# A change to a kernel

A Trainium2 kernel in raw Bass. Each change is traced through the code before it is run; then its result is given, and at the end why.

## The inputs

From the reference program:

~~~python
D_MODEL = 1024
BATCH = 1
SEQ = 256
DEPTH = 2
GRID_W = 64
HEAD_DIM = 128
ATTN_WIDTH = D_MODEL
N_HEADS = ATTN_WIDTH // HEAD_DIM
N_KV_HEADS = 2
GROUP = N_HEADS // N_KV_HEADS
KV_WIDTH = N_KV_HEADS * HEAD_DIM
Q_BLOCK = 128
ROPE_THETA = 10000.0
ROPE_HALF = HEAD_DIM // 2
POOL_WINDOWS = (2, 4, 8, 16)
N_POOL_GROUPS = 4
POOL_WIDTH = D_MODEL // 2
POOL_GROUP_DIM = POOL_WIDTH // N_POOL_GROUPS
IN_COLS = ATTN_WIDTH + 2 * KV_WIDTH + POOL_WIDTH + 2 * D_MODEL
N_PEER_HEADS = 8
PEER_QUERY_DIM = 512
SUBKEY_DIM = PEER_QUERY_DIM // 2
N_KEYS = 128
N_EXPERTS = N_KEYS * N_KEYS
PEER_TOPK = 16
TOKEN_BLOCK = 128
N_ADA = 6
EPS = 1e-6
CTX_LEN = 256
N_HEADS_2 = 16
HEAD_DIM_2 = D_MODEL // N_HEADS_2
D_FF = 2816
N_MIXERS = 2
NA_KH_MAX = 8
NA_KW = 16
NA_QC = 16
NA_KBW = 2 * NA_KW
CONV_W = 3
ROPE_BASE = 10000.0
N_MOD = 9
N_NA_LAYERS = (DEPTH + N_MIXERS - 1) // N_MIXERS
N_CONV_LAYERS = DEPTH // N_MIXERS
DN_ALPHA = (2.0 * DEPTH) ** 0.25
LN_EPS = 1e-6
def setup_inputs(seed=0):
    out = dict(first_inputs(seed))
    for name, value in second_inputs(seed + 1).items():
        if name != "x":
            out[name + "_2"] = value
    return out
def setup_inputs(seed=0):
    import zlib
    import numpy as np
    out = dict(_drawn_inputs(seed))
    spreads = {}
    factors = {'ada_b': 3.935,
     'norm_mix_w': 3.745,
     'q_norm_w': 8.0,
     'k_norm_w': 8.0,
     'pool_scale': 4.09,
     'norm_ffn_w': 2.795,
     'ctx_2': 200.0,
     'ada_b_2': 4.44,
     'na_rpb_2': 64.0,
     'c_ctx_2': 8.0}
    for name, (base, spread) in spreads.items():
        noise = np.random.default_rng([zlib.crc32(name.encode()), seed]).standard_normal(out[name].shape)
        drawn = base * np.exp(spread * noise) if base else spread * noise
        out[name] = jnp.asarray(drawn.astype(out[name].dtype))
    for name, factor in factors.items():
        out[name] = (out[name] * factor).astype(out[name].dtype)
    return out
~~~

## The kernel

This version passes the check below. Parts that the changes do not touch are left out, as marked.

~~~python
from collections import namedtuple
import numpy as np
import concourse.bass as bass
from concourse import mybir
from concourse.alu_op_type import AluOpType as ALU
F32 = mybir.dt.float32
F32R = mybir.dt.float32r
U32 = mybir.dt.uint32
ACT = mybir.ActivationFunctionType
AX = mybir.AxisListType
P = 128
D = 1024
KT = D // P
T = 256
TT = T // P
DEPTH = 2
GRID_W = 64
EPS = 1e-6
HEADS, KV_HEADS, HEAD_DIM = 8, 2, 128
# ... lines 20 to 23 left out
PEER_HEADS, TOPK, KEYS = 8, 16, 128
# ... lines 25 to 27 left out
FF_TILES = 22
ROWS = T // GRID_W
NA_KW = 16
# ... lines 31 to 35 left out
BATCH = 4
TURN_AT, GATES_FROM = 57, 60
EXP_AT = (26, 53)
# ... lines 39 to 44 stand in the diff
    def put(stage, units, name, columns):
        assert len(units) == len(columns), (stage, len(units), len(columns))
        for k, column in zip(units, columns):
            out[stage, k] = (name, column)
    def rows_of(js):
        return [4 + 3 * j for j in js]
    def beside_layer(l, name, columns):
        put(f"w_in.{l}", (2, 3, 4, 6, 7, 8, 10, 11, 12, 14, 16, 18, 20, 23, 25, 30), name, columns[0:16])
        put(f"pool_o.{l}", range(1, POOL_GROUPS), name, columns[16:19])
        put(f"attn_o.{l}", (2,), name, columns[19:20])
        put(f"w_out.{l}", (1, 3, 5, 6), name, columns[20:24])
# ... lines 56 to 66 stand in the diff
    put("kv_ctx", (0, 1, 2, 3, 5, 7, 9), "fold2", two[69:76])
    put("qkv", (0, 1, 2, 3, 5, 7, 9, 11, 15, 17, 19, 21), "fold2", two[76:88])
    put("ffn.0.1", rows_of(range(21)), "fold2", two[88:109])
    put("ffn.1.0", rows_of(range(21)), "fold2", two[109:130])
    put("conv_in", range(1, 13, 2), "fold2", two[130:136])
# ... lines 72 to 117 left out
    for name, units, split, source, groups in rows:
# ... lines 119 to 127 left out
    folded = [unit for unit in order if unit[0].startswith("fold")]
    place = {unit: q for q, unit in enumerate(order)}
    out, s, r, g = {}, 0, 0, 0
    for name, units, split, source, groups in rows:
        before = ROW_UNITS if name.startswith("w_in") else 0
# ... lines 133 to 137 left out
    spans = dict(zip(starts, zip(starts.values(), ends)))
# ... lines 139 to 161 left out
    at, out = 0, {}
# ... lines 163 to 169 left out
    at, out = 0, {}
# ... lines 171 to 174 left out
class Steps:
    def __init__(self):
        self.n = 0
    def one(self):
# ... lines 179 to 182 left out
        self.at = {}
    def __call__(self, name, k=1):
        self.at[name] = self.at.get(name, 0) + k
        return self.at[name]
def build(nc, ctx, stream, columns, tables, x_in, ctx_in, rpb, c_rows, norm_rows, head_rows, h_spill, c_spill, gate_spill, out):
    stages, order, place, spans, folded_units, fold_at, _ = plan()
    fold_after = folds_after()
# ... lines 190 to 192 left out
    def sb(name, shape, dt=F32):
        return ctx.enter_context(nc.sbuf_tensor(name, shape, dt))
# ... lines 195 to 200 stand in the diff
    wh = sb("wh", [P, 4, HALF], F32R)
    wl = sb("wl", [P, 4, HALF], F32R)
    side_at = -(-nc.sbuf_base // 32) * 32
    side = sb("side", [P, 3072])
    AP_ = side[:, 0:2 * T].rearrange("p (n w) -> p n w", w=T)
    AG = side[:, 2 * T:4 * T].rearrange("p (n w) -> p n w", w=T)
    HV = side[:, 2 * T:6 * T].rearrange("p (n w) -> p n w", w=T)
# ... lines 208 to 215 stand in the diff
    c_query = side[:, 0:D].rearrange("p (n w) -> p n w", w=D // 2)
    c_ffn = side[:, :].rearrange("p (n w) -> p n w", w=6 * T)[:, :, 4 * T:6 * T]
    arena_at = -(-nc.sbuf_base // 32) * 32
    arena = sb("arena", [P, T * KEYS])
    def in_arena(name, shape, at, dt):
        return nc.alloc_sbuf_tensor_at(name, shape, dt, offset=arena_at + 4 * at)
# ... lines 222 to 226 left out
    mod1 = sb("mod1", [P, DEPTH, 48])
    mod2 = sb("mod2", [P, 72 * DEPTH + 40])
    def second_mod(l, a, b, side=0):
        at = 72 * DEPTH if side else 72 * l
        return mod2[:, at + a:at + b]
    scale = sb("scale", [P, KT])
# ... lines 233 to 239 stand in the diff
    CHUNKS = [(tt, half) for half in range(2) for tt in range(TT)]
    def tokens_of(c):
        tt, half = CHUNKS[c]
        return XT[:, tt, HALF * half:HALF * (half + 1)]
# ... lines 244 to 250 stand in the diff
        return arena[:, at:at + n * w].rearrange("p (n w) -> p n w", w=w)
    def spread(view, n):
        return view.unsqueeze(1).broadcast_to([P, n, view.shape[-1]])
    def column(name, k=0, n=1):
        at = col_at[name][0]
        return cols[:, at + k:at + k + n]
    gates = arena[:, :].rearrange("p (t j) -> p t j", j=KEYS)
    PROJ, SQ, QW, ROT, ROPED, RMS = 0, 8192, 10752, 13312, 15872, 18432
# ... lines 259 to 272 left out
    QT, KTL, KTC, TMP, VNAT = 16384, 18432, 22528, 26624, 28672
# ... lines 274 to 288 left out
    TOKEN_HEADS = QK_HEADS * HEAD_DIM
    HEAD_WEIGHTS = PROJ + TT * TOKEN_HEADS
    COS_Q, SIN_Q, COS_K, SIN_K = (POOLX + T * n for n in range(4))
    SQUARE_SUMS, HEAD_ROOTS, HEAD_INVERSES = RMS, RMS + 32, RMS + 64
    def heads_of(at, tt, keys=False):
        first = at + tt * TOKEN_HEADS
# ... lines 295 to 299 left out
    cos2_q, sin2_q = A(TAB2 + 2 * T, T), A(TAB2 + 3 * T, T)
    swap2 = A(TAB2 + 4 * T, P)
# ... lines 302 to 309 stand in the diff
    def turned_tile(n, o):
        return banks[((0, 2, 1, 3), (0, 2, 1, 3), (0, 1, 6, 7), (0, 2, 1, 3))[n][o // 2]][:, (o % 2) * T:(o % 2 + 1) * T]
    def gate_row(half):
        return arena[:, GATE_ROW + HALF * half:GATE_ROW + HALF * (half + 1)]
    def norm_row(n, which, half):
        at = NORM_ROWS[n] + D * which + HALF * half
        return arena[:, at:at + HALF]
    raw_ready = [sem(f"raw_ready{i}") for i in range(4)]
    hi_ready = sem("hi_ready")
    lo_ready = sem("lo_ready")
    halves_free = sem("halves_free")
# ... lines 321 to 328 left out
    c_loaded = sem("c_loaded")
    rows_loaded = sem("rows_loaded")
# ... lines 331 to 336 stand in the diff
    folded = sem("folded")
    mod_ready = sem("mod_ready")
# ... lines 339 to 375 left out
    choices_turned = sem("choices_turned")
    choices_copied = sem("choices_copied")
# ... lines 378 to 383 stand in the diff
    ctx_staged = [sem(f"ctx_staged{i}") for i in range(2)]
    row_high = sem("row_high")
    row_ready = sem("row_ready")
    onehots_free = sem("onehots_free")
    gate_banks_free = sem("gate_banks_free")
# ... lines 389 to 421 left out
    out_ready = sem("out_ready")
    OPENED = 2
# ... lines 424 to 429 stand in the diff
    def batches_of(u):
        return [b for b in range(BATCHES) if GATES_FROM + b == u]
    CTX_FROM = 103
# ... lines 433 to 437 left out
    def sum_closed(engine, st, half):
        engine.wait_ge(halves_free, SLOTS + 2 * (st.s + st.units - 1) + half + 1)
    @block.sync
    def _(sp):
        seen = Seen()
        def released(q):
            name, k = order[q]
            if name in fold_at:
                return folded, folds_by(name, k)
            st = stages[name]
            return (lo_ready, 2 * (st.s + k) + 2) if st.split else (raw_used, st.r + k + 1)
        def load(q):
            name, k = order[q]
            source = fold_at[name] if name in fold_at else stages[name].source
            if q >= 4:
                sp.wait_ge(*released(q - 4))
            sp.dma_start(raw[:, q % 4, :], stream[source + k, :, :]).then_inc(raw_ready[q % 4], 16)
        sp.dma_start(c_kept[:, :, :], c_rows[0, :, :].rearrange("p (n w) -> p n w", w=D // 2)).then_inc(c_loaded, 16)
        for q in range(FIRST_FOLDS + 2):
            load(q)
        def load_h(l, j):
            sp.dma_start(HV[:, j % 4, :], h_spill[j, :, :]).then_inc(h_loaded[j % 4], 16)
# ... lines 460 to 492 stand in the diff
                if q >= 4:
                    sp.wait_ge(*released(q - 4))
                sp.dma_start(raw[:, q % 4, :], stream[st.source + k, :, :]).then_inc(raw_ready[q % 4], 16)
            rounds = (st.units - 4) // 4
            if rounds > 0:
                per = 8 if st.split else 4
                with sp.Fori(0, rounds) as i:
                    for b in range(4):
                        q = st.q + 4 + b
                        s, v = released(q - 4)
                        sp.wait_ge(s, v + per * i)
                        sp.dma_start(raw[:, q % 4:q % 4 + 1, :],
                                     stream[bass.ds(st.source + 4 + b + 4 * i, 1), :, :]
                                     .rearrange("a p n -> p a n")).then_inc(raw_ready[q % 4], 16)
            for k in range(4 + 4 * max(rounds, 0), st.units):
                q = st.q + k
                sp.wait_ge(*released(q - 4))
                sp.dma_start(raw[:, q % 4, :], stream[st.source + k, :, :]).then_inc(raw_ready[q % 4], 16)
        for c, (tt, half) in enumerate(CHUNKS):
            sp.wait_ge(out_ready, c + 1)
            sp.dma_start(out[:, tt, HALF * half:HALF * (half + 1)], tokens_of(c)).then_inc(stored, 16)
        sp.wait_ge(stored, 16 * len(CHUNKS))
    @block.gpsimd
    def _(pool):
# ... lines 517 to 520 left out
        pool.memset(mean_d[:, :], 1.0 / D).then_inc(constants_set, 1)
# ... lines 522 to 524 left out
        pool.wait_ge(folded, FIRST_FOLDS)
        for n in range(2):
            pool.dma_start(c_rows_at[:, n * D:(n + 1) * D], c_rows[1 + n, :, :]).then_inc(rows_loaded, 16)
        for l in range(DEPTH):
            if l:
# ... lines 530 to 537 stand in the diff
            pool.dma_start(A(HEAD_WEIGHTS, 2 * HEAD_DIM), head_rows[l, :, :]).then_inc(head_rows_loaded, 16)
            if l == 0:
# ... lines 540 to 554 stand in the diff
            if k >= 2:
                pool.wait_ge(xl_ready, made["ffn.0.0"] - KT + k - 1)
            pool.dma_start(HS[:, k % 2, :], ctx_in[:, k, :]).then_inc(ctx_staged[k % 2], 16)
        pool.wait_ge(xl_ready, made["ffn.0.0"])
        pool.wait_ge(gate_done, KEYS * DEPTH)
        pool.dma_start(c_ffn, c_spill[0, :, :].rearrange("p (n w) -> p n w", w=D // 2)).then_inc(ffn_c_loaded, 16)
        pool.wait_ge(space_free, DEPTH)
        pool.dma_start(tiles(CTX, KT), ctx_in).then_inc(tables_loaded, 16)
# ... lines 563 to 570 left out
        pool.tensor_scalar(tiles(CTX, KT), tiles(CTX, KT), ALPHA, None, ALU.mult).then_inc(view_ready, 1)
# ... lines 572 to 609 left out
    def _(act):
# ... lines 611 to 613 left out
        def hi(st, k, i=0, per=0):
            s, q = st.s + k, place[st.name, k]
            for half in range(2):
                if half == 0:
                    act.wait_ge(raw_ready[q % 4], 16 * (q // 4 + 1) + 4 * per * i)
                n = 2 * s + half
# ... lines 620 to 625 stand in the diff
            b = st.units if b is None else b
            def take(k, i, per):
                if evacuate is not None:
                    group_done(st, k, i, per)
                    bank = banks[OPENED + k] if opened and k < 2 else banks[4 + (st.g + k) % 2]
                    evacuate(k + per * i, bank, 2 + st.g + k + 1 + per * i)
            def step(k, i, per):
                hi(st, k + 1, i, per)
                take(k, i, per)
# ... lines 635 to 639 left out
            count = b - a - (b == st.units)
# ... lines 641 to 658 left out
        def to_arena(at, func=ACT.Copy, scale=1.0):
# ... lines 660 to 663 left out
        def pairs(st, nin, func, hooks=None, then=None, opened=False):
# ... lines 665 to 719 left out
        def operand(ks, source, shift=None, pair=first_pair):
# ... lines 721 to 731 left out
        def root(bank, dst):
            act.wait_ge(stat_ready, seen("stat_ready"))
            act.activation(dst, bank, ACT.Sqrt, bias=eps[:, 0:1]).then_inc(rms_ready, 1)
        def take_table(func):
            act.activation(small[:, UNREAD:UNREAD + 1], eps[:, 0:1], func)
        def token_root(bank, func, dst, updates=0):
# ... lines 738 to 741 left out
        def copy_sum(st):
            for half in range(2):
                sum_closed(act, st, half)
                act.activation(token_sums[:, 0, HALF * half:HALF * (half + 1)], banks[half][:, :],
                               ACT.Copy).then_inc(sum_copied[0], 1)
        act.wait_ge(c_loaded, 16)
        act.activation(c_kept[:, :, :], c_kept[:, :, :], ACT.Silu).then_inc(c_ready, 1)
# ... lines 749 to 753 left out
        for l in range(DEPTH):
            take_table(ACT.Sqrt)
            squares(X, SQ, *((x_done, "x_done") if l else (None, None)))
            root(banks[6][:, 0:T], rms)
# ... lines 758 to 763 stand in the diff
            product(st, None, 2, 8)
            def square_heads(tt, bank, at, n):
                act.activation(A(SQ + tt * TOKEN_HEADS + at, n), bank[:, 0:n], ACT.Square).then_inc(head_squares, 1)
            def root_heads(n, at, width):
                act.wait_ge(head_sums, 6 * l + n)
                act.activation(A(HEAD_ROOTS + at, width), A(SQUARE_SUMS + at, width), ACT.Sqrt, bias=eps[:, 0:1],
                               scale=1.0 / HEAD_DIM).then_inc(head_rms, 1)
            def normed_heads(tt, heads):
                for h in heads:
                    source = banks[6 + tt][:, (h - HEADS) * P:(h - HEADS + 1) * P] if h >= HEADS else \
                        banks[2 * tt + h // 4][:, (h % 4) * P:(h % 4 + 1) * P]
                    act.activation(A(PROJ + tt * TOKEN_HEADS + h * P, P), source, ACT.Copy,
                                   scale=head_column(HEAD_INVERSES, tt, h)).then_inc(heads_normed, 1)
# ... lines 777 to 819 left out
            def exps(h):
# ... lines 821 to 823 left out
                for qb in range(TT):
                    if hh >= 2:
                        act.wait_ge(transposed, hh - 1)
                    act.activation(A(PR + (h % 2) * 512 + qb * T, T), banks[HEAD_BANKS[h % 4]][:, qb * T:(qb + 1) * T],
                                   ACT.Exp, bias=small[:, o + 2 + qb:o + 3 + qb], scale=softmax_scale,
                                   accum_out=small[:, o + 4 + qb:o + 5 + qb]).then_inc(exp_done, 1)
# ... lines 830 to 835 left out
            for h in range(HEADS):
# ... lines 837 to 844 left out
                act.activation(XH[:, h, :], banks[2 + h % 2][:, 0:T], ACT.Copy).then_inc(xh_ready, 1)
# ... lines 846 to 850 left out
            def square_tile(k, bank, released):
                act.wait_ge(group_free, released)
# ... lines 853 to 859 left out
            U, V = stages[f"expert_u.{l}"], stages[f"expert_v.{l}"]
            for c in range(4):
                if c == 3:
                    hi(U, 0)
                for tt in range(TT):
                    if tt == 0:
                        act.wait_ge(route_scores, seen("route_scores"))
                    else:
# ... lines 868 to 881 stand in the diff
                    row_highs(0)
# ... lines 883 to 918 stand in the diff
            if l == 0:
                copy_sum(V)
            hi(stages["ffn.0.0" if l else "w_in.1"], 1)
        ctx_tiles, modul, rms = tiles(CTX, KT), tiles(TMP, KT), A(RMS2, T)
# ... lines 923 to 929 left out
        def order_gate(n):
            act.wait_ge(gate_loaded, 32 * (n + 1))
            act.activation(A(GATE_ROW, D).rearrange("p (k w) -> p k w", w=P),
                           A(GATE_SPREAD, D).rearrange("p (w k) -> p k w", k=KT), ACT.Copy).then_inc(gate_ready, 1)
        def token_statistics(n):
            for c in range(len(CHUNKS)):
                act.wait_ge(local_mean, len(CHUNKS) * n + c + 1)
                act.activation(A(SQUARED + HALF * c, HALF), tokens_of(c), ACT.Square, bias=stat(LOCAL + c),
                               accum_out=stat(SPREAD + c)).then_inc(spread_ready, 1)
            act.wait_ge(variance_ready, n + 1)
            act.activation(stat(DEVIATION, TT), stat(VARIANCE, TT), ACT.Sqrt, bias=eps[:, 0:1],
                           scale=1.0 / D).then_inc(deviation_ready, 1)
        def boundary(n):
            token_statistics(n)
            act.wait_ge(inverse_ready, n + 1)
            part = XT[:, 0, T:D]
# ... lines 946 to 979 left out
        st = stages["kv_ctx"]
# ... lines 981 to 993 left out
        product(st, None, 15, 16, then=stages["qkv"])
        values(st, 2)
        st = stages["qkv"]
        product(st, to_arena(QT), 0, 16)
        product(st, None, 16, 24, then=stages["na_o"])
        values(st, 0)
        before = DEPTH * HEADS
# ... lines 1001 to 1039 left out
        st = stages["conv_o"]
# ... lines 1041 to 1053 left out
    def _(dve):
        seen = Seen()
        steps = Steps()
        tt_op = dve.tensor_tensor
        MUL, ADD, SUB = ALU.mult, ALU.add, ALU.subtract
        def step(ins):
            ins.then_inc(dve_step, steps.one())
        def settle():
            dve.wait_ge(dve_step, steps.n)
        def lo(st, k, i=0, per=0):
            s, q = st.s + k, place[st.name, k]
            for half in range(2):
                n = 2 * s + half
# ... lines 1067 to 1093 stand in the diff
            b = st.units if b is None else b
            def take(k, i, per):
                if evacuate is not None:
                    group_done(st, k, i, per)
                    bank = banks[OPENED + k] if opened and k < 2 else banks[4 + (st.g + k) % 2]
                    evacuate(k + per * i, bank)
            def one(k, i, per):
# ... lines 1101 to 1107 left out
            count = b - a - (b == st.units)
# ... lines 1109 to 1119 left out
        def summed(at):
            def evacuate(k, bank):
                dve.wait_ge(parts_copied, seen("parts_copied"))
                part = arena[:, bass.ds(at + k * T, T)]
# ... lines 1124 to 1130 left out
        def pairs(st, nin, combine, hooks=None, then=None, opened=False):
# ... lines 1132 to 1198 left out
        def rest(ks, source, shift=None, pair=first_pair):
# ... lines 1200 to 1224 left out
        def scale_plus_one(dst, src, weight=None):
            step(dve.tensor_scalar(dst, src, 1.0, None, ADD))
            settle()
            if weight is not None:
                step(tt_op(dst, dst, weight, MUL))
                settle()
        def add_bias(l, which, a, b, sides=1):
            last = (f"fold1.{l}", b - 1) if which == 1 else ("fold2", 72 * l + b - 1)
            dve.wait_ge(folded, folds_by(*last))
            if which == 1:
                step(tt_op(mod1[:, l, a:b], mod1[:, l, a:b], column(f"ada_b.{l}", a, b - a), ADD))
            else:
                for side in range(sides):
                    view = second_mod(l, a, b, side)
                    step(tt_op(view, view, column(f"ada_b_2.{l}", a, b - a), ADD))
            settle()
# ... lines 1241 to 1255 left out
        def operand_coefficients(l, base, side, weight, bias=None):
# ... lines 1257 to 1267 left out
        def context_factors():
            operand_coefficients(0, 0, 1, None)
        X_ = X[:, :, :]
        for l in range(DEPTH):
# ... lines 1272 to 1452 left out
            for h in range(HEADS):
# ... lines 1454 to 1458 left out
                tt_op(XL[:, h, :], banks[2 + h % 2][:, 0:T], XH[:, h, :].bitcast(F32), SUB).then_inc(xl_ready, 1)
            dve.wait_ge(pool_gated, 4 * (l + 1))
            def gate_attention(k, bank):
                tt_op(A(ATTNO + k * T, T), bank[:, 0:T], A(PROJ + (16 + k) * T, T), MUL).then_inc(group_free, 1)
# ... lines 1463 to 1465 left out
                tt_op(modul[:, k, :], A(ATTNO + k * T, T), A(PROJ + (24 + k) * T, T), ADD).then_inc(m_ready, 1)
# ... lines 1467 to 1472 left out
            scale_plus_one(scale[:, :], mod1[:, l, 32:40], column(f"norm_ffn.{l}", 0, KT))
            invert(A(RMS, T))
            operand(X_, modul, factor, shift2, A(RMS, T))
            product(stages[f"query.{l}"], summed(QUERY), opened=True)
# ... lines 1477 to 1485 stand in the diff
                scores = tiles(SCORES + tt * LISTS * KEYS, LISTS, KEYS)
                repl = tiles(REPL, LISTS, KEYS)
                vals, idxf = tiles(VALS, LISTS, TOPK), tiles(IDXF, LISTS, TOPK)
# ... lines 1489 to 1596 left out
            while fed[0] <= TURN_AT + 2:
                feed()
            for tt in range(TT):
                tokens = slice(tt * P, (tt + 1) * P)
# ... lines 1601 to 1606 stand in the diff
            def batch(view):
# ... lines 1608 to 1639 stand in the diff
            row_lows(0)
            gated(1)
# ... lines 1642 to 1658 stand in the diff
                    staged = HS[:, k % 2, :]
                    dve.tensor_scalar(staged, staged, coef[:, 0, k:k + 1], coef[:, 1, k:k + 1], MUL, ADD)\
                       .then_inc(m_ready, 1)
                k = ctx_tile_at(j, 2) if l else None
                if k is not None:
                    dve.wait_ge(xh_ready, seen("xh_ready"))
                    tt_op(XL[:, k, :], HS[:, k % 2, :], XH[:, k, :].bitcast(F32), SUB).then_inc(xl_ready, 1)
# ... lines 1666 to 1686 left out
        def centre(view, tile_wise=True):
# ... lines 1688 to 1746 left out
        st = stages["kv_ctx"]
# ... lines 1748 to 1763 left out
        st = stages["qkv"]
# ... lines 1765 to 1783 left out
        before = DEPTH * HEADS
# ... lines 1785 to 1827 left out
            def gated(c):
                tt, half = CHUNKS[c]
                if tt == 0:
                    dve.wait_ge(first_tokens, 2 * n + half + 1)
                else:
                    sum_closed(dve, st, half)
                step(tt_op(A(GATED + HALF * c, HALF), banks[2 * tt + half][:, :], gate_row(half), MUL))
                at["gated", c] = steps.n
# ... lines 1836 to 1923 left out
        def ffn(name, l, which, n, then, after=None):
# ... lines 1925 to 1943 left out
        st = stages["conv_in"]
        cu, conv = tiles(CU, KT, T + 2), tiles(CT, KT)
        b_gate, c_gate, hv = tiles(CONV, KT), tiles(CONV + 8 * T, KT), tiles(CONV + 16 * T, KT)
        product(st, None, 0, 4, opened=True)
# ... lines 1948 to 2004 left out
        begun = [weighted_out(0)]
# ... lines 2006 to 2014 left out
    def _(pe):
# ... lines 2016 to 2073 left out
        def product(st, a=0, b=None, pair=first_pair, opened=False, merged=False):
# ... lines 2075 to 2113 left out
        def token_rows(st, k, i, per, j, first, final, by_tokens=False):
# ... lines 2115 to 2161 left out
        def pairs(st, nin, hooks=None, pair=first_pair, before_acc=None, opened=False):
# ... lines 2163 to 2231 left out
        for l in range(DEPTH):
# ... lines 2233 to 2324 left out
            pe.wait_ge(group_free, 2 + stages[f"query.{l}"].g + 32)
            for c in range(4):
                q = st.q + c
                pe.wait_ge(raw_ready[q % 4], 16 * (q // 4 + 1))
# ... lines 2329 to 2338 left out
            U, V = stages[f"expert_u.{l}"], stages[f"expert_v.{l}"]
            first = l * BATCHES
            def spread_choices(b):
# ... lines 2342 to 2351 stand in the diff
                tile(U, u, 0, 0, banks[4 + (U.g + u) % 2][:, 0:T], first_pair)
# ... lines 2353 to 2363 left out
            pe.wait_ge(gate_banks_free, 2 + BATCHES * (l + 1))
            def row(j, i=0, start=False, final=False):
                pe.wait_ge(row_ready, KEYS * l + j + 1 + 2 * i)
# ... lines 2367 to 2385 left out
        st = stages["kv_ctx"]
# ... lines 2387 to 2397 left out
        st = stages["qkv"]
# ... lines 2399 to 2415 left out
        before = DEPTH * HEADS
# ... lines 2417 to 2518 left out
    at, n = table_places()
    out = np.zeros((P, n), np.float32)
    def put(name, value):
        a, w = at[name]
        out[:, a:a + w] = value
# ... lines 2524 to 2557 left out
    first = np.clip(qc - NA_KW // 2, 0, GRID_W - NA_KW)
# ... lines 2559 to 2568 left out
    stream = np.empty((placed, P, UNIT), np.float32)
    def put(name, units):
        at = stages[name].source
        stream[at:at + len(units)] = units
# ... lines 2573 to 2601 left out
    at = stages["qkv"].source + 2 * KT
# ... lines 2603 to 2608 left out
    at, n = column_places()
    out = np.empty((P, n), np.float32)
    def put(name, v):
        a, w = at[name]
        out[:, a:a + w] = np.asarray(v).reshape(w, P).T
# ... lines 2614 to 2636 left out
def kernel(**inputs):
# ... lines 2638 to 2649 left out
    nc = bacc.Bacc("TRN2", target_bir_lowering=False, num_devices=1)
# ... lines 2651 to 2657 stand in the diff
    r = run_bass_kernel_spmd(nc, [arrays], core_ids=[0])
    y = r.results[0]["out_t"]
    return np.ascontiguousarray(y.transpose(1, 0, 2).reshape(T, D))[None]
~~~

## The check

Each version is built for the chip and then run in the instruction-level simulator with its race detector on. The run must end, and the outputs must be finite and agree with the reference within bounds. A version can fail by a data race, a semaphore race, a deadlock, NaN or inf, wrong values, a read of memory that it has not written, or a refusal by the build. The simulator fills memory that was never written with NaN and refuses most reads of bytes that still belong to an earlier tile. The race detector takes semaphore waits and drains, with what follows from them, as order. Queue order serves between TensorE's matmuls and transposes, except in the row-tile case below; on another engine it does not order a compute instruction's write after an earlier compute instruction's read, whatever the distance. It also counts as data races, when nothing orders them, two engines on one PSUM bank and 32-partition quadrant, reads included; two matmuls from different row tiles of one tiling mode into one bank and quadrant; and two Pool instructions in which different Q7 cores both read or both write the same 16 partitions, the cores being counted from each operand's start partition. A wait on an engine's compute instruction covers its earlier compute instructions. Most reads of SBUF or PSUM bytes last written under another tensor's name are refused, padding included.

## Change 1, to the kernel above

~~~diff
--- before.py
+++ after.py
@@ -39,6 +39,11 @@
 POOL_MIX_AFTER = 28
 UNIT = 1024
 HALF = UNIT // 2
+EARLY_COLUMNS = 7
+FOLDED_BESIDE_VALUES = (range(4, 119, 5), range(4, 88, 6))
+MIXED_FOLDS = [("fold2", n // 3) if n % 3 == 2 else ("fold1.1", n - n // 3) for n in range(21)] + \
+              [("fold1.1", 14), ("fold1.1", 15)]
+COEFFICIENTS_AT = (120, 92)
 Stage = namedtuple("Stage", "name units split source q s r g")
 def folds_after():
     out = {}
@@ -56,11 +61,13 @@
         put(f"query.{l}", range(3, 32, 4), name, columns[24:32])
     one = list(range(6 * KT))
     beside_layer(0, "fold1.0", one[16:48])
-    put("expert_u.0", range(66, 114, 3), "fold1.1", one[0:16])
     beside_layer(1, "fold1.1", one[16:48])
     two = list(range(DEPTH * 72))
     put("query.1", (5, 9, 13, 17, 21, 25, 29, 30), "fold2", two[40:48])
-    put("expert_u.1", range(64, 106, 2), "fold2", two[0:21])
+    place_of = dict(zip(FOLDED_BESIDE_VALUES[0], MIXED_FOLDS))
+    for k, (name, column) in place_of.items():
+        put("expert_v.0", (k,), name, [column])
+    put("expert_v.1", FOLDED_BESIDE_VALUES[1], "fold2", two[EARLY_COLUMNS:21])
     put("ffn.0.0", rows_of((2, 3, 4) + tuple(range(10, 21))), "fold2", two[21:35])
     put("ffn.0.0.x", rows_of(range(21)), "fold2", two[35:40] + two[48:64])
     put("ffn.0.0.x", [3 + 3 * j for j in (1, 2, 3, 4, 7)], "fold2", two[64:69])
@@ -195,6 +202,7 @@
     def sem(name):
         return ctx.enter_context(nc.semaphore(name))
     X = sb("X", [P, KT, T])
+    xhl_at = -(-nc.sbuf_base // 32) * 32
     XHL = sb("XHL", [P, KT, 2, T], F32R)
     XH, XL = XHL[:, :, 0, :], XHL[:, :, 1, :]
     raw = sb("raw", [P, 4, UNIT])
@@ -208,8 +216,7 @@
     AH = nc.alloc_sbuf_tensor_at("AH", [P, 2, T], F32R, offset=side_at + 4 * 6 * T)
     AL = nc.alloc_sbuf_tensor_at("AL", [P, 2, T], F32R, offset=side_at + 4 * 8 * T)
     HOT = BATCH * P
-    hot_j = side[:, 0:2 * HOT].rearrange("p (n w) -> p n w", w=HOT)
-    by_weight = side[:, 2 * HOT:4 * HOT].rearrange("p (n w) -> p n w", w=HOT)
+    hot_i = nc.alloc_sbuf_tensor_at("hot_i", [P, 2, HOT], F32R, offset=side_at)
     unweighted = side[:, 4 * HOT:5 * HOT]
     HS = side[:, 5 * HOT:5 * HOT + 2 * T].rearrange("p (n w) -> p n w", w=T)
     c_rows_at = side[:, 0:2 * D]
@@ -233,7 +240,13 @@
     coef = sb("coef", [P, 2, KT])
     view_coef = sb("view_coef", [P, 2, KT])
     routed = sb("routed", [P, 3, T])
+    c_kept_at = -(-nc.sbuf_base // 32) * 32
     c_kept = sb("c_kept", [P, 2, D // 2])
+    by_weight = [nc.alloc_sbuf_tensor_at(f"by_weight{n}", [P, BATCH, 2, P], F32R, offset=at)
+                 for n, at in enumerate((side_at + 4 * 2 * HOT, c_kept_at))]
+    c_experts, c_context, unread_experts = (
+        nc.alloc_sbuf_tensor_at(name, [P, 2, D // 2], F32, offset=xhl_at + 4 * 2 * T * k)
+        for name, k in (("c_experts", 6), ("c_context", 4), ("unread_experts", 2)))
     small = sb("small", [P, 64])
     UNREAD = 62
     XT = X[:, :, :].rearrange("p k t -> p (k t)").rearrange("p (n w) -> p n w", w=D)
@@ -244,7 +257,12 @@
     def stat(at, n=1):
         return small[:, at:at + n]
     TOTAL, LOCAL, SPREAD, APART, BETWEEN, MEAN, VARIANCE, DEVIATION, INVERSE, OFFSET = (0, 4, 8, 12, 14, 16, 18, 20, 22, 24)
-    banks = [ctx.enter_context(nc.psum_tensor(f"bank{i}", [P, 512], F32)) for i in range(8)]
+    bank = ctx.enter_context(nc.psum_tensor("bank", [P, 8, 512], F32))
+    banks = [bank[:, i, :] for i in range(8)]
+    weight_parts = (arena[:, T * KEYS - T:T * KEYS], routed[:, 2, :])
+    def gate_halves(b):
+        first = 2 * (b % 2)
+        return bank[:, first:first + 2, :].rearrange("p b (t n w) -> p (b t) n w", n=2, w=P)
     def A(at, n):
         return arena[:, at:at + n]
     def tiles(at, n, w=T):
@@ -302,8 +320,7 @@
     mask = A(TAB2 + 4 * T + P, GRID_W)
     TURN_BANKS = (0, 1, 2, 3, 6)
     SUMS = 30720
-    c_experts = tiles(SUMS + D, 2, D // 2)
-    unread_experts, unread_ffn = tiles(SUMS, 2, D // 2), tiles(QT, 2, D // 2)
+    unread_ffn = tiles(QT, 2, D // 2)
     token_sums = tiles(SUMS, TT, D)
     def turned_sum(o):
         return banks[(0, 2, 1, 3)[o // 2]][:, (o % 2) * T:(o % 2 + 1) * T]
@@ -331,6 +348,7 @@
     c_stored = sem("c_stored")
     query_c_loaded = sem("query_c_loaded")
     experts_c_loaded = sem("experts_c_loaded")
+    kept_c_loaded = sem("kept_c_loaded")
     context_c_loaded = sem("context_c_loaded")
     ffn_c_loaded = sem("ffn_c_loaded")
     c_ready = sem("c_ready")
@@ -378,6 +396,8 @@
     onehots_ready = sem("onehots_ready")
     unweighted_ready = sem("unweighted_ready")
     weighted_ready = sem("weighted_ready")
+    lows_weighted = sem("lows_weighted")
+    lows_copied = sem("lows_copied")
     h_stored = [sem(f"h_stored{i}") for i in range(2)]
     h_loaded = [sem(f"h_loaded{i}") for i in range(4)]
     gate_done = sem("gate_done")
@@ -424,6 +444,11 @@
     PAIR_BANKS, SWAP_BANKS = (4, 0), (0, 1, 2, 3, 6, 7, 6, 7)
     SLOTS = 4
     BATCHES = T // BATCH
+    WHOLE_UNITS = range(GATES_FROM + 2, GATES_FROM + BATCHES)
+    def weighed_by_vector(b):
+        return [(n, 1) for n in range(BATCH - 2 - b % 2, BATCH)]
+    def weighed_by_scalar(b):
+        return [(n, 0) for n in range(BATCH)] + [(n, 1) for n in range(BATCH - 2 - b % 2)]
     block = ctx.enter_context(nc.Block())
     def folds_by(name, k):
         return folded_units.index((name, k)) + 1
@@ -460,33 +485,25 @@
         def load_values(l):
             st = stages[f"expert_v.{l}"]
             sp.wait_ge(onehots_free, 2 + BATCHES * (l + 1))
-            for j in range(8):
+            at, end = spans[st.name]
+            for j in range(KEYS):
                 if j >= 4:
                     sp.wait_ge(gate_done, KEYS * l + j - 3)
                 sp.wait_ge(h_stored[j % 2], 16 * (KEYS // 2 * l + j // 2 + 1))
                 load_h(l, j)
-                load(st.q + j)
-            for n in range(2):
-                sp.wait_ge(h_stored[n], 16 * KEYS // 2 * (l + 1))
-            with sp.Fori(0, KEYS // 4 - 2) as i:
-                for b in range(4):
-                    sp.wait_ge(gate_done, KEYS * l + 8 + b - 3 + 4 * i)
-                    sp.dma_start(HV[:, b:b + 1, :], h_spill[bass.ds(8 + b + 4 * i, 1), :, :]
-                                 .rearrange("a p n -> p a n")).then_inc(h_loaded[b], 16)
-                    q = st.q + 8 + b
-                    s, v = released(q - 4)
-                    sp.wait_ge(s, v + 8 * i)
-                    sp.dma_start(raw[:, q % 4:q % 4 + 1, :], stream[bass.ds(st.source + 8 + b + 4 * i, 1), :, :]
-                                 .rearrange("a p n -> p a n")).then_inc(raw_ready[q % 4], 16)
+                upto = place[st.name, j + 1] if j + 1 < KEYS else end
+                for q in range(at, upto):
+                    load(q)
+                at = upto
         for st in stages.values():
             if st.name.startswith("pool_mix"):
+                continue
+            if st.name.startswith("expert_v"):
+                load_values(int(st.name[-1]))
                 continue
             if st.name in mixed_stages:
                 for q in range(*spans[st.name]):
                     load(q)
-                continue
-            if st.name.startswith("expert_v"):
-                load_values(int(st.name[-1]))
                 continue
             for k in range(4 if st.units >= 4 else st.units):
                 q = st.q + k
@@ -530,8 +547,6 @@
                 pool.wait_ge(xl_ready, made["w_in.1"])
                 pool.dma_start(c_query, c_spill[0, :, :].rearrange("p (n w) -> p n w", w=D // 2))\
                     .then_inc(query_c_loaded, 16)
-                pool.dma_start(c_experts, c_spill[0, :, :].rearrange("p (n w) -> p n w", w=D // 2))\
-                    .then_inc(experts_c_loaded, 16)
                 pool.wait_ge(space_free, l)
             pool.dma_start(A(TAB1, 2 * T + POOL_GROUPS * T),
                            tables[:, at1:at1 + 2 * T + POOL_GROUPS * T]).then_inc(tables_loaded, 16)
@@ -540,15 +555,20 @@
                 pool.wait_ge(c_ready, 2)
                 for n in range(2):
                     pool.dma_start(c_spill[n, :, :], c_rows_at[:, n * D:(n + 1) * D]).then_inc(c_stored, 16)
-                pool.wait_ge(c_stored, 32)
-            else:
-                pool.wait_ge(folded, folds_by("fold1.1", 47))
-                pool.dma_start(c_kept[:, :, :], c_spill[1, :, :].rearrange("p (n w) -> p n w", w=D // 2))\
-                    .then_inc(context_c_loaded, 16)
+                pool.dma_start(c_spill[2, :, :].rearrange("p (n w) -> p n w", w=D // 2), c_kept[:, :, :])\
+                    .then_inc(c_stored, 16)
+                pool.wait_ge(c_stored, 48)
             U = stages[f"expert_u.{l}"]
             for u in range(KEYS):
                 pool.wait_ge(group_free, 2 + U.g + u + 1)
                 pool.dma_start(h_spill[u, :, :], HS[:, u % 2, :]).then_inc(h_stored[u % 2], 16)
+            pool.wait_ge(onehots_free, 2 + BATCHES * (l + 1))
+            pool.dma_start(c_kept[:, :, :], c_spill[1 if l else 2, :, :].rearrange("p (n w) -> p n w", w=D // 2))\
+                .then_inc(context_c_loaded if l else kept_c_loaded, 16)
+            pool.wait_ge(halves_free, SLOTS + 2 * (U.s + KEYS))
+            for n, view in enumerate((c_experts, c_context)):
+                pool.dma_start(view[:, :, :], c_spill[n, :, :].rearrange("p (n w) -> p n w", w=D // 2))\
+                    .then_inc(experts_c_loaded, 16)
         for n in range(2):
             pool.wait_ge(h_stored[n], 16 * KEYS // 2 * DEPTH)
         for k in range(KT):
@@ -620,6 +640,12 @@
                 act.wait_ge(halves_free, n + 1 + 2 * per * i)
                 act.activation(wh[:, n % 4, :], raw[:, q % 4, HALF * half:HALF * (half + 1)],
                                ACT.Copy).then_inc(hi_ready, 1)
+        def hi_whole(st, k):
+            n, q = 2 * (st.s + k), place[st.name, k]
+            act.wait_ge(raw_ready[q % 4], 16 * (q // 4 + 1))
+            act.wait_ge(halves_free, n + 2)
+            act.activation(wh[:, n % 4:n % 4 + 2, :].rearrange("p n w -> p (n w)"), raw[:, q % 4, :],
+                           ACT.Copy).then_inc(hi_ready, 2)
         def group_done(st, k, i=0, per=0):
             act.wait_ge(halves_free, SLOTS + 2 * (st.s + k + 1) + 2 * per * i)
         def product(st, evacuate=None, a=0, b=None, then=None, opened=False, both=False):
@@ -758,6 +784,8 @@
             if l == 0:
                 hi(stages["w_in.0"], 0)
                 hi(stages["w_in.0"], 1)
+            else:
+                act.wait_ge(folded, folds_by(*MIXED_FOLDS[-1]))
             operand(range(KT), modul, lambda k: mod1[:, l, k:k + 1])
             st = stages[f"w_in.{l}"]
             hi(st, 2)
@@ -868,14 +896,16 @@
                         act.wait_ge(raw_used, stages[f"sub_keys.{l}"].r + c + 1)
                     act.activation(A(SCORES + tt * LISTS * KEYS + c * 512, 512), banks[6 + tt][:, :],
                                    ACT.Copy).then_inc(route_evacuated, 1)
-            def row_highs(j, i=0):
-                act.wait_ge(gate_done, KEYS * l + j + 1 + 4 * i)
+            def row_highs(j):
+                act.wait_ge(gate_done, KEYS * l + j + 1)
                 if j >= 2:
-                    act.wait_ge(halves_free, SLOTS + 2 * (V.s + j - 2 + 1) + 8 * i)
+                    act.wait_ge(halves_free, SLOTS + 2 * (V.s + j - 2 + 1))
                 act.activation(AH[:, j % 2, :], AP_[:, j % 2, :], ACT.Copy).then_inc(row_high, 1)
             first = l * BATCHES
             for u in range(KEYS):
-                if u + 1 < KEYS:
+                if u + 1 in WHOLE_UNITS:
+                    hi_whole(U, u + 1)
+                elif u + 1 < KEYS:
                     hi(U, u + 1)
                 else:
                     hi(V, 0)
@@ -883,36 +913,32 @@
                 for b in batches_of(u):
                     act.wait_ge(unweighted_ready, first + b + 1)
                     act.wait_ge(onehots_free, first + b + 1)
-                    for n in range(BATCH):
+                    for n, part in weighed_by_scalar(b):
                         t = BATCH * b + n
-                        last = act.activation(by_weight[:, b % 2, n * P:(n + 1) * P], unweighted[:, n * P:(n + 1) * P],
-                                              ACT.Copy, scale=routed[:, 2, t:t + 1])
+                        last = act.activation(by_weight[b % 2][:, n, part, :], unweighted[:, n * P:(n + 1) * P], ACT.Copy,
+                                              scale=weight_parts[part][:, t:t + 1])
                     last.then_inc(weighted_ready, 1)
+                for b in batches_of(u - 2):
+                    act.wait_ge(onehots_free, 2 + first + b + 1)
+                    act.activation(A(b * HOT, HOT).rearrange("p (t w) -> p t w", w=P), gate_halves(b)[:, :, 1, :],
+                                   ACT.Copy).then_inc(lows_copied, 1)
                 group_done(U, u)
                 if l or u >= 2:
                     act.wait_ge(h_stored[u % 2], 16 * (KEYS // 2 * l + u // 2))
                 act.activation(HS[:, u % 2, :], banks[4 + (U.g + u) % 2][:, 0:T], ACT.Gelu).then_inc(group_free, 1)
-                for b in batches_of(u - 2):
-                    act.wait_ge(onehots_free, 2 + first + b + 1)
-                    if l and HOT * b >= SUMS:
-                        act.wait_ge(folded, folds_by("fold2", 20))
-                    act.activation(A(b * HOT, HOT), banks[b % 2][:, :], ACT.Copy).then_inc(gate_banks_free, 1)
                 if u in EXP_AT:
                     act.wait_ge(top_shifted, seen("top_shifted"))
                     w = A(CHOICES + 384 * EXP_AT.index(u) + 256, P)
                     act.activation(w, w, ACT.Exp).then_inc(top_exp, 1)
             hi(V, 1)
             row_highs(1)
-            unrolled = CTX_FROM - 1 if l else KEYS - 2
-            with act.Fori(0, unrolled // 4) as i:
-                for j in range(2, 6):
-                    hi(V, j, i, 4)
-                    row_highs(j, i)
-            for j in range(2 + unrolled // 4 * 4, KEYS):
+            for j in range(2, KEYS):
                 hi(V, j)
                 row_highs(j)
                 k = ctx_tile_at(j, 1) if l else None
                 if k is not None:
+                    if k == 0:
+                        act.wait_ge(folded, folds_by("fold2", 20))
                     act.wait_ge(m_ready, seen("m_ready"))
                     act.activation(XH[:, k, :], HS[:, k % 2, :], ACT.Copy).then_inc(xh_ready, 1)
             hi(stages["ffn.0.0" if l else "w_in.1"], 0)
@@ -1067,27 +1093,40 @@
                 dve.wait_ge(hi_ready, n + 1 + 2 * per * i)
                 tt_op(wl[:, n % 4, :], raw[:, q % 4, HALF * half:HALF * (half + 1)], wh[:, n % 4, :].bitcast(F32),
                       SUB).then_inc(lo_ready, 1)
-            if (st.name, k) in fold_after:
+            if (st.name, k) in fold_after and not st.name.startswith("expert_v"):
                 fold(st.name, *fold_after[st.name, k])
+        def fold_context(name, n):
+            q = place[name, n]
+            dve.wait_ge(experts_c_loaded, 32)
+            dve.wait_ge(raw_ready[q % 4], 16 * (q // 4 + 1))
+            unit = raw[:, q % 4, :].rearrange("p (n w) -> p n w", w=D // 2)
+            dve.scalar_tensor_tensor(unread_experts[:, :, :], unit, 1.0, c_context[:, :, :], MUL, MUL, accum_out=second_mod(0, n, n + 1, 1))
         def fold(host, name, n):
             q = place[name, n]
             if name == "fold2":
                 l, at = divmod(n, 72)
                 dst = second_mod(l, at, at + 1)
-                c, loaded, unread = ((c_query, query_c_loaded, None) if host == "query.1" else
-                                     (c_experts, experts_c_loaded, unread_experts) if host == "expert_u.1" else
-                                     (c_ffn, ffn_c_loaded, unread_ffn))
-                dve.wait_ge(loaded, 16)
+                c, loaded, count = ((c_query, query_c_loaded, 16) if host == "query.1" else
+                                    (c_experts[:, :, :], experts_c_loaded, 32 * (int(host[-1]) + 1)) if host.startswith("expert_v") else
+                                    (c_ffn, ffn_c_loaded, 16))
+                dve.wait_ge(loaded, count)
             else:
                 c, dst = c_kept[:, :, :], mod1[:, int(name[-1]), n:n + 1]
                 dve.wait_ge(c_ready, 1)
+                if host.startswith("expert_v"):
+                    dve.wait_ge(kept_c_loaded, 16)
             dve.wait_ge(raw_ready[q % 4], 16 * (q // 4 + 1))
             unit = raw[:, q % 4, :].rearrange("p (n w) -> p n w", w=D // 2)
-            if name == "fold2" and n < 40:
+            if name == "fold2" and n < 40 and not host.startswith("expert_v"):
                 dve.wait_ge(context_c_loaded, 16)
-                dve.scalar_tensor_tensor(unread, unit, 1.0, c_kept[:, :, :], MUL, MUL,
+                dve.scalar_tensor_tensor(unread_ffn, unit, 1.0, c_kept[:, :, :], MUL, MUL,
                                          accum_out=second_mod(0, n, n + 1, 1))
             dve.scalar_tensor_tensor(unit, unit, 1.0, c, MUL, MUL, accum_out=dst).then_inc(folded, 1)
+        def lo_whole(st, k):
+            n, q = 2 * (st.s + k), place[st.name, k]
+            dve.wait_ge(hi_ready, n + 2)
+            high, low = (view[:, n % 4:n % 4 + 2, :].rearrange("p n w -> p (n w)") for view in (wh, wl))
+            tt_op(low, raw[:, q % 4, :], high.bitcast(F32), SUB).then_inc(lo_ready, 2)
         def group_done(st, k, i=0, per=0):
             dve.wait_ge(halves_free, SLOTS + 2 * (st.s + k + 1) + 2 * per * i)
         def product(st, evacuate=None, a=0, b=None, then=None, opened=False):
@@ -1477,9 +1516,12 @@
             U, V = stages[f"expert_u.{l}"], stages[f"expert_v.{l}"]
             lo(U, 0)
             fed = [1]
-            dve.wait_ge(c_stored, 32)
+            dve.wait_ge(c_stored, 48)
             def feed():
-                lo(U, fed[0])
+                if fed[0] in WHOLE_UNITS:
+                    lo_whole(U, fed[0])
+                else:
+                    lo(U, fed[0])
                 fed[0] += 1
             for tt in range(TT):
                 RI, RJ, RW = (CHOICES + 384 * tt + P * n for n in range(3))
@@ -1601,6 +1643,11 @@
                 dve.wait_ge(choices_turned, seen("choices_turned"))
                 step(dve.tensor_copy(routed[:, :, tokens], banks[tt][:, 0:3 * P].rearrange("p (n w) -> p n w", w=P)))
             settle()
+            high, low = weight_parts
+            step(dve.tensor_copy(high.bitcast(F32R), low))
+            settle()
+            step(tt_op(low, low, high, SUB))
+            settle()
             assert fed[0] == GATES_FROM
             def over_tokens(n, b):
                 return routed[:, n, BATCH * b:BATCH * (b + 1)].unsqueeze(2).broadcast_to([P, BATCH, P])
@@ -1608,32 +1655,42 @@
                 return view.rearrange("p (t w) -> p t w", w=P)
             first = l * BATCHES
             keys = spread(iota[:, :], BATCH)
+            def close_gates(b):
+                dve.wait_ge(lows_copied, first + b + 1)
+                part = batch(A(b * HOT, HOT))
+                tt_op(part, gate_halves(b)[:, :, 0, :], part, ADD).then_inc(gate_banks_free, 1)
             for b in range(BATCHES):
                 while fed[0] <= GATES_FROM + b:
                     feed()
                 if b or l:
                     dve.wait_ge(weighted_ready, first + b)
-                tt_op(batch(unweighted), keys, over_tokens(0, b), ALU.is_equal).then_inc(unweighted_ready, 1)
+                    dve.wait_ge(lows_weighted, first + b)
+                tt_op(batch(unweighted), keys, over_tokens(1, b), ALU.is_equal).then_inc(unweighted_ready, 1)
                 dve.wait_ge(onehots_free, first + b + 1)
-                tt_op(batch(hot_j[:, b % 2, :]), keys, over_tokens(1, b), ALU.is_equal).then_inc(onehots_ready, 1)
+                tt_op(batch(hot_i[:, b % 2, :]), keys, over_tokens(0, b), ALU.is_equal).then_inc(onehots_ready, 1)
+                dve.wait_ge(unweighted_ready, first + b + 1)
+                for n, part in weighed_by_vector(b):
+                    t = BATCH * b + n
+                    last = dve.tensor_scalar(by_weight[b % 2][:, n, part, :], unweighted[:, n * P:(n + 1) * P],
+                                             weight_parts[part][:, t:t + 1], None, MUL)
+                last.then_inc(lows_weighted, 1)
+                if b >= 3:
+                    close_gates(b - 3)
+            for b in range(BATCHES, BATCHES + 3):
+                feed()
+                close_gates(b - 3)
             while fed[0] < KEYS:
                 feed()
-            def gated(j, i=0, more=0):
-                dve.wait_ge(h_loaded[j % 4], 16 * (KEYS // 4 * l + j // 4 + 1) + 16 * i)
+            def gated(j):
+                dve.wait_ge(h_loaded[j % 4], 16 * (KEYS // 4 * l + j // 4 + 1))
                 tt_op(AP_[:, j % 2, :].unsqueeze(2), HV[:, j % 4, :].unsqueeze(2),
-                      gates[:, :, bass.ds(j + more, 1)], MUL).then_inc(gate_done, 1)
-            def row_lows(j, i=0):
-                dve.wait_ge(row_high, KEYS * l + j + 1 + 4 * i)
+                      gates[:, :, bass.ds(j, 1)], MUL).then_inc(gate_done, 1)
+            def row_lows(j):
+                dve.wait_ge(row_high, KEYS * l + j + 1)
                 if j >= 2:
-                    dve.wait_ge(halves_free, SLOTS + 2 * (V.s + j - 2 + 1) + 8 * i)
+                    dve.wait_ge(halves_free, SLOTS + 2 * (V.s + j - 2 + 1))
                 tt_op(AL[:, j % 2, :], AP_[:, j % 2, :], AH[:, j % 2, :].bitcast(F32), SUB).then_inc(row_ready, 1)
             add_bias(l, 1, 40, 48)
-            if l == 0:
-                add_bias(1, 1, 0, 16)
-                scale_plus_one(scale[:, :], mod1[:, 1, 8:16], column("norm_mix.1", 0, KT))
-            else:
-                add_bias(0, 2, 0, 16, sides=2)
-                context_factors()
             dve.wait_ge(gate_banks_free, 2 + BATCHES * (l + 1))
             gated(0)
             lo(V, 0)
@@ -1642,17 +1699,29 @@
             lo(V, 1)
             row_lows(1)
             gated(2)
-            unrolled = CTX_FROM - 1 if l else KEYS - 2
-            with dve.Fori(0, unrolled // 4) as i:
-                for j in range(2, 6):
-                    lo(V, j, i, 4)
-                    row_lows(j, i)
-                    gated(j + 1, i, 4 * i)
-            for j in range(2 + unrolled // 4 * 4, KEYS):
+            begun = None
+            for j in range(2, KEYS):
                 lo(V, j)
                 row_lows(j)
                 if j + 1 < KEYS:
                     gated(j + 1)
+                if begun is not None:
+                    fold(V.name, *begun)
+                    begun = None
+                if (V.name, j) in fold_after:
+                    name, n = fold_after[V.name, j]
+                    if name == "fold2":
+                        fold_context(name, n)
+                        begun = (name, n)
+                    else:
+                        fold(V.name, name, n)
+                if j == COEFFICIENTS_AT[l]:
+                    if l == 0:
+                        add_bias(1, 1, 0, 16)
+                        scale_plus_one(scale[:, :], mod1[:, 1, 8:16], column("norm_mix.1", 0, KT))
+                    else:
+                        add_bias(0, 2, 0, 16, sides=2)
+                        context_factors()
                 k = ctx_tile_at(j, 0) if l else None
                 if k is not None:
                     dve.wait_ge(ctx_staged[k % 2], 16 * (k // 2 + 1))
@@ -2342,10 +2411,11 @@
                 pe.wait_ge(gate_banks_free, first + b + 1)
                 pe.wait_ge(onehots_ready, first + b + 1)
                 pe.wait_ge(weighted_ready, first + b + 1)
+                pe.wait_ge(lows_weighted, first + b + 1)
                 for n in range(BATCH):
-                    at = slice(n * P, (n + 1) * P)
-                    last = pe.matmul(banks[b % 2][:, at], by_weight[:, b % 2, at], hot_j[:, b % 2, at], start=True,
-                                     stop=True)
+                    out = banks[2 * (b % 2) + n // 2][:, (n % 2) * T:(n % 2 + 1) * T]
+                    last = pe.matmul(out.rearrange("p (n w) -> p n w", n=2), hot_i[:, b % 2, n * P:(n + 1) * P],
+                                     by_weight[b % 2][:, n, :, :], start=True, stop=True)
                 last.then_inc(onehots_free, 1)
             for u in range(KEYS):
                 pe.wait_ge(group_free, U.g + u + 1)
@@ -2651,7 +2721,7 @@
     args = [nc.dram_tensor(name, a.shape, F32, kind="ExternalInput").ap() for name, a in arrays.items()]
     out = nc.dram_tensor("out_t", (P, TT, D), F32, kind="ExternalOutput").ap()
     h_spill = nc.dram_tensor("h_spill", (KEYS, P, T), F32, kind="Internal").ap()
-    c_spill = nc.dram_tensor("c_spill", (2, P, D), F32, kind="Internal").ap()
+    c_spill = nc.dram_tensor("c_spill", (3, P, D), F32, kind="Internal").ap()
     gate_spill = nc.dram_tensor("gate_spill", (len(BOUNDARIES), D), F32, kind="Internal").ap()
     with ExitStack() as ctx:
         build(nc, ctx, *args, h_spill, c_spill, gate_spill, out)
~~~

### Trace

1. Hunks in order.
   - New constants: `EARLY_COLUMNS`, `FOLDED_BESIDE_VALUES`, `MIXED_FOLDS`, `COEFFICIENTS_AT`. Folds move from `expert_u` to `expert_v`.
   - `hot_i` (F32R, side) replaces `hot_j`. `by_weight` becomes two F32R tensors, one over side and one over `c_kept`.
   - `c_experts`, `c_context` and `unread_experts` are laid over `XHL` tiles 6-7, 4-5 and 2-3.
   - PSUM becomes one tensor `bank`, with `gate_halves` and `weight_parts`.
   - New semaphores: `kept_c_loaded`, `lows_weighted`, `lows_copied`.
   - `load_values` is unrolled, and loads follow `place`.
   - Pool stores `c_kept` to `c_spill[2]`, reloads it, and loads `c_experts` and `c_context` in each layer.
   - ACT gains `hi_whole`, the split weighing and the low copies; its loops are unrolled.
   - DVE gains `fold_context`, `lo_whole` and `close_gates`; its V loop is unrolled with deferred folds.
   - The PE gate matmul takes `hot_i` as stationary operand and 256 moving columns. `c_spill` has 3 rows.

2. Fold counts. `range(4,119,5)` is 4..114, 23 entries. `MIXED_FOLDS` has 21+2: fold2 0..6 at n=2,5,..,20, and fold1.1 0..13 plus 14, 15. `range(4,88,6)` is 4..82, 14 entries, and `two[7:21]` has 14. Every column is placed once. How `plan` orders the units is left out.

3. Overlay sizes. `by_weight[1]` is 4·2·128 = 1024 floats, as is `c_kept` (2·512). `by_weight[0]` covers side 1024..2047, `hot_i` 0..1023 and `unweighted` 2048..2559, all disjoint. Each context tensor is 1024 floats, two `XHL` tiles of 512.

4. Does `by_weight[1]` overwrite `c_kept` while it is still needed? DVE's `wait_ge(c_stored, 48)` covers the three stores. ACT writes after `unweighted_ready`, and DVE's layer folds come earlier, followed by a `settle()`. The reload waits `onehots_free` at 2+64(l+1), when all gate matmuls are done. A fold on `expert_v` waits `kept_c_loaded` 16 before reading. The bytes are under the right name again.

5. Gate arithmetic. `hot_i` compares routed row 0, and the moving operand holds row 1 times the high and low weights. The output is [i, part, j]. For n=0..3 the bank is 2(b%2)+n//2 and the column (n%2)·256, which matches `gate_halves`. For even b DVE does n=2,3 of part 1 and ACT the other six; for odd b DVE does 1,2,3. All eight slices are written.

6. `weight_parts[0]` is arena 32512..32767. The copy for b=63 writes 32256..32767. It waits `onehots_free` at 2+first+64, so PE has finished batch 63, which itself waited for both weighing semaphores. The last reads precede the overwrite.

7. Can the gate pipeline jam? Closing batch b happens at DVE iteration b+3. It needs `lows_copied`, produced by ACT at u=62+b ahead of `group_done`. PE needs that close only for batch b+2. DVE at b+3 needs PE batch b+1, which needs close b-1, already issued at iteration b+2. The final three come after the loop: b=61, 62, 63 need u=123, 124, 125, with units 124..126 fed between. ACT's copy and DVE's read of the same banks are ordered by `lows_copied`. No cycle shows in the printed lines.

8. `hi_whole` waits `halves_free` n+2, the value that the second half needs, and n is even, so slots 0-1 or 2-3 are contiguous. `lo_whole` waits `hi_ready` n+2. Both increment by 2, so later counts hold.

9. Raw slots with the deferred fold. The order is V_j, F, V_{j+1}, .., V_{j+4}. V_{j+4} reuses F's slot and waits for F. DVE folds F in iteration j+1, after `gated(j+2)`, whose H load precedes V_{j+2}; V_{j+2} itself waits only for V_{j-1}. This makes progress.

10. Context loads, layer 0. Pool waits `halves_free` at SLOTS+2(U.s+128), so PE is done with `XHL`, then issues two DMAs, each adding 16 to `experts_c_loaded`. At j=14 (n=2) DVE runs `fold_context("fold2", 0)`: `dve.wait_ge(experts_c_loaded, 32)`. The full 32 is both DMAs, so the layer-0 read is covered. Before w_in.1 rewrites `XHL`, ACT waits for the last mixed fold, and XL on DVE follows `xh_ready`.

11. Layer 1. `XHL` is rewritten by the operands of w_in.1 and later stages, so `c_context` has to be loaded again. Pool does so, taking the semaphore from 32 to 64. `fold` uses `32 * (int(host[-1]) + 1)`, which is 64 for `expert_v.1`. `fold_context`, however, takes no host and waits `experts_c_loaded` at 32 in both layers. Is 32 already met in layer 1? Yes, since layer 0.

12. Follow the first trip in layer 1. At j=4, `fold_context("fold2", 7)` runs before `fold`, which is deferred to j=5 by `begun`. DVE waits 32 (stale) and `raw_ready`, a sync-queue load, then reads `c_context[:, :, :]`. Could another wait give the order?
    - `h_loaded` follows `h_stored`, whose DMAs precede the context DMA on Pool. The Trainium skill's DMA page says completion is ordered only by the full semaphore count, so an earlier DMA proves nothing.
    - `gate_done`, `row_high` and `hi_ready` come from ACT and DVE, and none of the printed lines there waits on the context load.
    - `context_c_loaded` belongs to the earlier `c_kept` DMA and is waited for only in the ffn folds.
    - `ctx_staged` comes at j near 103.

    Nothing orders the layer-1 DMA write of `c_context` before this read. The wait for 64 comes one iteration later, too late for column 7. Later columns are covered by it.

13. What does the read find? DVE at j=4 follows V unit 2 on PE, several microseconds after Pool could issue the DMAs, so the data may well have landed. If not, the bytes still belong to `XHL` and the read would be refused. Either way the pair is unordered.

14. Does `unread_experts` race with U's matmuls on tiles 2-3? `lo(V,4)` waits `hi_ready`, which waits `halves_free` past U. That write is ordered.

15. Weighing. One fault stands: the constant 32 in `fold_context`, with `c_context` read in layer 1 unordered against its reload. It exists on every schedule. A refusal of stale `XHL` bytes depends on timing and ranks below. The forecast is a data race between Pool's `c_context` DMA and the DVE read at j=4 of layer 1.

Verdict before the run: it fails with a data race (chance of passing: 4 in 100).

### Result

The version failed with a data race.

~~~text
RaceCondition: Single-core race (core 0)
READ(c_context_55) without proper synchronization with prior op WRITE(c_context_55) that updates experts_c_loaded to 64, but this READ only waited on experts_c_loaded >= 32. The prior op is SDMA packets on SWDGE queue 0 (qPoolDynamic) engines 0,1,2,3,4,5,6,7,8,9,10,11,12,13,14,15 (#275 on engine 0).
Prior Instruction I-3677 :  PL DMACopy out=[dt.float32@c_context_55_set:[[1024, 128], [1, 1024]]] in=[dt.float32@c_spill_set+131072:[[1024, 128], [1, 1024]]] queue=qPoolDynamic mode=Copy oob_is_err=True cce_op=AluOpType.bypass single_packet=False ant_dge_precooked=False  update:S[experts_c_loaded]+=16
Current Instruction I-19623 : DVE TensorScalarPtr wait:S[raw_ready2]>=2720 out=[dt.float32@unread_experts_56_set:[[1024, 128], [1, 1024]], dt.float32@mod2_set+151:[[184, 128], [1, 1]]] in=[dt.float32@raw_set+2048:[[4096, 128], [1, 1024]], 1, dt.float32@c_context_55_set:[[1024, 128], [1, 1024]]] op0=AluOpType.mult reverse0=False op1=AluOpType.mult reverse1=False apply_transpose=False is_tensor_scalar_addr=False is_scalar_tensor_tensor=True is_tensor_tensor_scan=False negate_second_output=False 
~~~

## Trying a fix

Steps 11 and 12 found it: `fold_context` waits for `experts_c_loaded` at 32 in both layers, while layer 1's Pool reload of `c_context` raises it to 64. The message names that DMA write and the DVE read into `unread_experts`. The wait needs the host's layer, as `fold` has.

~~~diff
--- before.py
+++ after.py
@@ -1096,7 +1096,7 @@
             if (st.name, k) in fold_after and not st.name.startswith("expert_v"):
                 fold(st.name, *fold_after[st.name, k])
-        def fold_context(name, n):
+        def fold_context(host, name, n):
             q = place[name, n]
-            dve.wait_ge(experts_c_loaded, 32)
+            dve.wait_ge(experts_c_loaded, 32 * (int(host[-1]) + 1))
             dve.wait_ge(raw_ready[q % 4], 16 * (q // 4 + 1))
             unit = raw[:, q % 4, :].rearrange("p (n w) -> p n w", w=D // 2)
@@ -1712,5 +1712,5 @@
                     name, n = fold_after[V.name, j]
                     if name == "fold2":
-                        fold_context(name, n)
+                        fold_context(V.name, name, n)
                         begun = (name, n)
                     else:
~~~

In layer 1 the read now waits for 64, which is reached only when both reloads have landed in full; layer 0 keeps 32. No deadlock should follow: Pool's reloads wait for gate matmuls and expert_u matmuls, which end before the first fold on expert_v.1. The deferred `fold` still follows and its `folded` increment covers the context write. The remaining risk is a later fault near the context operands or ffn folds that the first one hid. Chance of passing: 88 in 100.

The patched version passed the check.

The pass confirms that `fold_context` needed the layer's count. The patch cures the fault: layer 1's read now follows both reloads, and layer 0 keeps 32. The read also waits for the `c_experts` reload, because both DMAs count on one semaphore and only the full 64 covers the `c_context` reload. The moved folds, gate halves and reloads all stay. No other printed wait on `experts_c_loaded` needs mending, and the patched version was not run on a chip.

## Why change 1 failed

The rule that decides the case is the detector's: a wait on a DMA's semaphore orders a read after that DMA only if its count includes the DMA's full increment, and here no other wait gave the order. The Trainium skill's DMA page agrees that only the full increment says the data has landed. Before the change `c_experts` and the context copy in `c_kept` were each loaded once, so constant waits of 16 were enough. A chip has the same hole: a late DMA could leave stale operand bytes for that column.

The trace in hindsight. Steps 11 and 12 decided it, and the run bears them out: the wait was already met in layer 0, and the first layer-1 fold comes at j = 4, column 7. The place agrees by arithmetic, since 72·2 + 7 = 151 is the column's offset in `mod2` and 131072 = 128·1024 is the start of `c_spill[1]`. The counts recomputed agree: 23 and 14 folds, and closes at u = 123, 124 and 125. Step 9 assumes that each fold unit directly follows its host unit; `plan`, which orders the units, is left out, as step 2 says. "Several microseconds" in step 13 is a guess. The refusal of stale `XHL` bytes that step 13 allows shares this cause, and the patched version did not meet it. Its pass settles the doubts of steps 4 to 9 and 14 for the simulator only.

To carry over. When a helper with a constant semaphore threshold reads data that is loaded again in each layer, check that the threshold counts that layer's load or that another wait already orders the read, and look at the first use, before any sibling wait covers it.
